# A change to a kernel

A Trainium2 kernel in Tile for eight cores. Each change is traced through the code before it is run; then its result is given, and at the end why.

## The inputs

From the reference program:

~~~python
D_MODEL = 1024
BATCH = 1
SEQ = 256
DEPTH = 1
D_MIX = D_MODEL
N_ATTN_HEADS = 8
ATTN_HEAD_DIM = 64
D_ATTN = N_ATTN_HEADS * ATTN_HEAD_DIM
D_POOL = D_MIX - D_ATTN
POOL_WINDOWS = (2, 4, 8, 16)
N_POOL_GROUPS = len(POOL_WINDOWS)
POOL_GROUP_DIM = D_POOL // N_POOL_GROUPS
D_IN = 3 * D_ATTN + D_POOL
MOBA_BLOCK = 256
MOBA_TOPK = 3
Q_CHUNK = 32
N_MEM = 256
XA_HEADS = 4
XA_HEAD_DIM = D_MODEL // XA_HEADS
D_FF = 2816
MACARON_WEIGHT = 0.5
RMS_EPS = 1e-6
kernel_name = "hybrid_moba_pool_macaron_block"
_drawn_inputs = setup_float32
def setup_float32(seed: int = 0) -> dict:
    key = jax.random.key(0)
    ks = jax.random.split(key, 24)
    def nrm(k, shape, fan_in):
        return jax.random.normal(k, shape, jnp.float32) * fan_in ** -0.5
    def gain(k, shape):
        return 1.0 + 0.1 * jax.random.normal(k, shape, jnp.float32)
    L = DEPTH
    return {
        "x": jax.random.normal(ks[0], (BATCH, SEQ, D_MODEL), jnp.float32),
        "mem": jax.random.normal(ks[1], (BATCH, N_MEM, D_MODEL), jnp.float32),
        "ffn1_pre_g": gain(ks[2], (L, D_MODEL)),
        "ffn1_w_gate": nrm(ks[3], (L, D_MODEL, D_FF), D_MODEL),
        "ffn1_w_up": nrm(ks[4], (L, D_MODEL, D_FF), D_MODEL),
        "ffn1_w_down": nrm(ks[5], (L, D_FF, D_MODEL), D_FF),
        "ffn1_post_g": gain(ks[6], (L, D_MODEL)),
        "mix_pre_g": gain(ks[7], (L, D_MODEL)),
        "w_in": nrm(ks[8], (L, D_MODEL, D_IN), D_MODEL),
        "pool_w": nrm(ks[9], (L, N_POOL_GROUPS, POOL_GROUP_DIM, POOL_GROUP_DIM), POOL_GROUP_DIM),
        "pool_scale": gain(ks[10], (L, D_POOL)),
        "w_out": nrm(ks[11], (L, D_MIX, D_MODEL), D_MIX),
        "mix_post_g": gain(ks[12], (L, D_MODEL)),
        "xa_pre_g": gain(ks[13], (L, D_MODEL)),
        "mem_g": gain(ks[14], (L, D_MODEL)),
        "xa_wq": nrm(ks[15], (L, D_MODEL, XA_HEADS * XA_HEAD_DIM), D_MODEL),
        "xa_wkv": nrm(ks[16], (L, D_MODEL, 2 * XA_HEADS * XA_HEAD_DIM), D_MODEL),
        "xa_wo": nrm(ks[17], (L, XA_HEADS * XA_HEAD_DIM, D_MODEL), XA_HEADS * XA_HEAD_DIM),
        "xa_post_g": gain(ks[18], (L, D_MODEL)),
        "ffn2_pre_g": gain(ks[19], (L, D_MODEL)),
        "ffn2_w_gate": nrm(ks[20], (L, D_MODEL, D_FF), D_MODEL),
        "ffn2_w_up": nrm(ks[21], (L, D_MODEL, D_FF), D_MODEL),
        "ffn2_w_down": nrm(ks[22], (L, D_FF, D_MODEL), D_FF),
        "ffn2_post_g": gain(ks[23], (L, D_MODEL)),
    }
def setup_float32(seed=0):
    import zlib
    import numpy as np
    out = dict(_drawn_inputs(seed))
    spreads = {}
    factors = {}
    for name, (base, spread) in spreads.items():
        noise = np.random.default_rng([zlib.crc32(name.encode()), seed]).standard_normal(out[name].shape)
        drawn = base * np.exp(spread * noise) if base else spread * noise
        out[name] = __import__('jax').numpy.asarray(drawn.astype(out[name].dtype))
    for name, factor in factors.items():
        out[name] = (out[name] * factor).astype(out[name].dtype)
    return out
def setup_inputs():
    return {k: jnp.asarray(v).astype(jnp.bfloat16) for k, v in setup_float32(0).items()}
~~~

## The kernel

This version passes the check below.

~~~python
import numpy as np
import ml_dtypes
import concourse.bass as bass
from concourse import mybir
from concourse.masks import make_identity
BF = mybir.dt.bfloat16
F32 = mybir.dt.float32
ALU = mybir.AluOpType
ACT = mybir.ActivationFunctionType
AX = mybir.AxisListType
EPS = 1e-6
C8 = ("core_a", "core_b", "hbm")
C4 = ("core_a", "core_b")
FW = (128, 128, 96)
NH, TW, OW = 2, 128, 16
def input_shard_spec():
    return {
        "ffn1_w_gate": (None, None, C8),
        "ffn1_w_up": (None, None, C8),
        "ffn1_w_down": (None, C8, None),
        "ffn2_w_gate": (None, None, C8),
        "ffn2_w_up": (None, None, C8),
        "ffn2_w_down": (None, C8, None),
        "pool_w": (None, C4, None, "hbm"),
        "pool_scale": (None, C8),
        "xa_wq": (None, None, C4),
        "xa_wo": (None, C4, None),
    }
def _tables():
    s = np.arange(256)[:, None]
    t = np.arange(256)[None, :]
    pool = np.zeros((8, 256, 256), np.float32)
    for c in range(8):
        w = (2, 4, 8, 16)[c // 2]
        inside = (s <= t) & (s > t - w)
        pool[c] = np.where(inside, 1.0 / np.minimum(t + 1, w), 0.0) - (s == t)
    bias = np.zeros((8, 256, 256), np.float32)
    q, k = s, t
    for h in range(8):
        slope = 2.0 ** (-(h + 1))
        bias[h] = np.where(k <= q, -slope * (q - k), -1e30)
    return pool.astype(ml_dtypes.bfloat16), bias.astype(ml_dtypes.bfloat16)
def kernel(tc, ins, outs):
    nc = tc.nc
    V, S, T, G = nc.vector, nc.scalar, nc.tensor, nc.gpsimd
    pool_np, bias_np = _tables()
    pool_tab = nc.inline_tensor(pool_np.reshape(8 * 256, 256), name="pooltab")
    bias_tab = nc.inline_tensor(bias_np.reshape(8 * 256, 256), name="biastab")
    blk_np = (np.kron(np.eye(16), np.ones((4, 4))) / 1024).astype(ml_dtypes.bfloat16)
    blk_tab = nc.inline_tensor(blk_np, name="blktab")
    pid = nc.partition_id()
    SYNC = mybir.DependencyInfo(mybir.DependencyClass.Sync, mybir.DependencyReason.DATA)
    ET = mybir.EngineType
    H = range(2)
    with (
        tc.sbuf_pool(name="w", bufs=1) as wp,
        tc.sbuf_pool(name="a", bufs=1) as ap_,
        tc.sbuf_pool(name="t", bufs=4) as tp,
        tc.psum_pool(name="ps", bufs=1) as pp,
    ):
        def bank(shape, dt=F32):
            return pp.tile(shape, dt, name="bank", tag="bank", bufs=7)
        first = {}
        def mm(tile, out, lhsT, rhs, stop):
            f = first.get(id(tile))
            i = T.matmul(out, lhsT=lhsT, rhs=rhs, start=f is None, stop=stop, skip_group_check=True)
            if f is None:
                first[id(tile)] = (i, tile)
            return i
        def rbuf(name, f, dt=BF):
            return ap_.tile([128, 8, f], dt, name=name)
        bufs = {}
        for h in H:
            for n in ("ag0", "ag2"):
                bufs[n, h] = rbuf(f"{n}_{h}", 128)
            for n in ("a2a0", "a2a1", "a2a3"):
                for c in H:
                    bufs[n, h, c] = rbuf(f"{n}_{h}_{c}", 64)
            bufs["ago", h] = ap_.tile([64, 8, 256], BF, name=f"ago_{h}")
            for n in ("rb1", "rb3"):
                bufs[n, h] = rbuf(f"{n}_{h}", OW, F32)
        xin = ap_.tile([128, 2, 8, 128], BF, name="xin")
        rin = ap_.tile([128, 2, 8, OW], F32, name="rin")
        for h in H:
            bufs["ag1", h] = xin[:, h]
            bufs["rb2", h] = rin[:, h]
        for c in H:
            bufs["a2a2", c] = rbuf(f"a2a2_{c}", 64)
        keys = list(bufs)
        def full(b):
            return b if isinstance(b, bass.AP) else b[:]
        trig = {}
        with (
            tc.collective(replica_groups=[list(range(8))], shared_outs=[full(bufs[k]) for k in keys], sems=len(keys)) as cc,
            tc.manual_schedule(engines={ET.PE, ET.DVE, ET.Activation, ET.SP, ET.Pool}),
        ):
            sem = dict(zip(keys, cc.sems))
            def send(key, src, **pattern):
                d = full(bufs[key])
                inc = cc.remote_dma_broadcast_einops(d, src, remote_sem=sem[key], **pattern)
                for i in reversed(nc.cur_bb.bb.instructions):
                    if "Hostgen" in type(i).__name__:
                        trig[key] = i
                        break
                cc.wait_inc(sem[key], inc, acquire=[d])
                return bufs[key]
            def gather(key, src):
                return send(key, src, repeat="R p f -> S p R f")
            def alltoall(key, src):
                return send(key, src, rearrange="R p S f -> S p R f")
            x_tm = wp.tile([128, 2, 1024], BF, name="x_tm")
            ident = wp.tile([128, 128], BF, name="ident")
            g1row = wp.tile([8, 128], BF, name="g1row")
            xo_tm = wp.tile([32, 1024], BF, name="xo_tm")
            S.preload_act_table_set("natural_log_exp_and_others")
            make_identity(nc, ident[:])
            S.dma_start(out=g1row[:], in_=ins["ffn1_pre_g"][0].rearrange("(r c) -> r c", r=8))
            xv = ins["x"][0].rearrange("(a p) d -> p a d", p=128)
            for q in range(2):
                nc.sync.dma_start(out=x_tm[:, 0, 512 * q : 512 * q + 512], in_=xv[:, 0, 512 * q : 512 * q + 512])
            zero = wp.tile([128, 512], BF, name="zero")
            V.memset(zero[:], 0.0)
            psrow = wp.tile([1, 128], BF, name="psrow")
            V.memset(psrow[:], 0.0)
            grow = wp.tile([64, 128], BF, name="grow")
            gnames = ["ffn1_post_g", "mix_pre_g", "mix_post_g", "xa_pre_g", "xa_post_g", "ffn2_pre_g", "ffn2_post_g", "mem_g"]
            for i, n in enumerate(gnames):
                G.dma_start(out=grow[8 * i : 8 * i + 8, :], in_=ins[n][0].rearrange("(r c) -> r c", r=8))
            G.dma_start(out=psrow[:, 64:128], in_=ins["pool_scale"][:, :])
            def ld(out, in_, after=None):
                i = nc.sync.dma_start(out=out, in_=in_)
                if after is not None:
                    tc.add_manual_dep(i.ins, after.name, SYNC, reason="pace")
                return i
            def load_gu(n, step, after=None, mid=None):
                wg = wp.tile([128, 8, 352], BF, name=f"wg{n}")
                wu = wp.tile([128, 8, 352], BF, name=f"wu{n}")
                gv = ins[f"ffn{n}_w_gate"][0].rearrange("(k p) f -> p k f", p=128)
                uv = ins[f"ffn{n}_w_up"][0].rearrange("(k p) f -> p k f", p=128)
                for k in range(0, 8, step):
                    ld(wg[:, k : k + step, :], gv[:, k : k + step, :], after)
                    ld(wu[:, k : k + step, :], uv[:, k : k + step, :], after)
                    if mid is not None and k == 0:
                        mid()
                return wg, wu
            def load_d(n, after=None):
                wd = wp.tile([128, 3, 1024], BF, name=f"wd{n}")
                dv = ins[f"ffn{n}_w_down"][0]
                for i, fw in enumerate(FW):
                    ld(wd[0:fw, i, :], dv[i * 128 : i * 128 + fw, :], after)
                    if n == 1 and i < 2:
                        ld(m_tm[:, i, :], ins["mem"][0][i * 128 : i * 128 + 128, :])
                return wd
            m_tm = wp.tile([128, 2, 1024], BF, name="m_tm")
            wg1, wu1 = load_gu(1, 2, None, lambda: nc.sync.dma_start(out=x_tm[:, 1, :], in_=xv[:, 1, :]))
            wd1 = load_d(1)
            for h in H:
                S.dma_start(out=xo_tm[16 * h : 16 * h + 16, :], in_=ins["x"][0][bass.ds(pid * 16 + h * 128, 16), :])
            bias = wp.tile([128, 2, 256], BF, name="bias")
            ptab = wp.tile([128, 2, 256], BF, name="ptab")
            pw = wp.tile([128, 64], BF, name="pw")
            wo1 = wp.tile([128, 1024], BF, name="wo1")
            wk_ = wp.tile([128, 8, 256], BF, name="wk_")
            wv_ = wp.tile([128, 8, 256], BF, name="wv_")
            wq = wp.tile([128, 8, 256], BF, name="wq")
            wo = wp.tile([128, 2, 1024], BF, name="wo")
            def load_bias(after):
                ld(bias[:], bias_tab[bass.ds(pid * 256, 256), :].rearrange("(a p) t -> p a t", p=128), after)
            def load_ptab(after):
                ld(ptab[:], pool_tab[bass.ds(pid * 256, 256), :].rearrange("(a p) t -> p a t", p=128), after)
                ld(pw[:], ins["pool_w"][0, 0], after)
            def load_wout(after):
                wov = ins["w_out"][0]
                ld(wo1[0:64, :], wov[bass.ds(pid * 64, 64), :], after)
                ld(wo1[64:128, :], wov[bass.ds(pid * 64 + 512, 64), :], after)
            def load_kv(after):
                kvv = ins["xa_wkv"][0].rearrange("(k p) n -> p k n", p=128)
                for w, off in ((wk_, 0), (wv_, 1024)):
                    for k in (0, 4):
                        ld(w[:, k : k + 4, :], kvv[:, k : k + 4, bass.ds((pid // 2) * 256 + off, 256)], after)
            def load_q(after, ks):
                v = ins["xa_wq"][0].rearrange("(k p) n -> p k n", p=128)
                for k in ks:
                    ld(wq[:, k : k + 4, :], v[:, k : k + 4, :], after)
            def load_o(after, aa):
                for a in aa:
                    ld(wo[:, a, :], ins["xa_wo"][0][a * 128 : a * 128 + 128, :], after)
            wi = ins["w_in"][0].rearrange("(k p) n -> p k n", p=128)
            wqk = wp.tile([128, 8, 128], BF, name="wqk")
            wvp = wp.tile([128, 8, 192], BF, name="wvp")
            ld(wqk[:, :, 0:64], wi[:, :, bass.ds(pid * 64, 64)])
            ld(wqk[:, :, 64:128], wi[:, :, bass.ds(pid * 64 + 512, 64)])
            def load_v(after):
                ld(wvp[:, :, 0:64], wi[:, :, bass.ds(pid * 64 + 1024, 64)], after)
            def load_p(after):
                for k in (0, 4):
                    ld(wvp[:, k : k + 4, 64:192], wi[:, k : k + 4, bass.ds((pid // 2) * 128 + 1536, 128)], after)
            load_v(None)
            load_p(None)
            gp3 = wp.tile([64, 2, 128], F32, name="gp3")
            gp3b = wp.tile([64, 256], BF, name="gp3b")
            blkb = wp.tile([64, 64], BF, name="blkb")
            blk = wp.tile([64, 64], F32, name="blk")
            ld(gp3b[:], ins["ffn2_post_g"][0].rearrange("(k d) -> k d", k=4).unsqueeze(0).to_broadcast([16, 4, 256]))
            ld(blkb[:], blk_tab[:, :])
            onesm = wp.tile([128, 128], BF, name="onesm")
            V.memset(onesm[:], 1.0 / 1024)
            ones = wp.tile([128, 128], BF, name="ones")
            V.memset(ones[:], 1.0)
            onef = wp.tile([1, 1], F32, name="onef")
            V.memset(onef[:], 1.0)
            epst = wp.tile([128, 1], F32, name="epst")
            V.memset(epst[:], EPS)
            wps = pp.tile([128, 512], F32, name="warm", tag="warm", bufs=1)
            def warm(n, cols=256):
                for _ in range(n):
                    T.matmul(wps[:, 0:cols], lhsT=zero[:, 0:128], rhs=zero[:, 0:cols], start=True, stop=True, skip_group_check=True)
            SETS = {"exp": "natural_log_exp_and_others", "silu": "silu_and_others"}
            tab = {"kind": "exp"}
            def use_table(kind):
                S.preload_act_table_set(SETS[kind])
                tab["kind"] = kind
            def phase(kind, i):
                assert tab["kind"] == kind
            def rsqrt(out, in_):
                l = tp.tile(list(in_.shape), F32, name="lnt")
                phase("exp", S.activation(l[:], in_, ACT.Ln, bias=epst[0 : in_.shape[0], :]))
                phase("exp", S.activation(out, l[:], ACT.Exp, scale=-0.5))
            warm(15)
            gps = bank([128, 8], BF)
            T.transpose(gps[:], g1row[:], ident[0:8, 0:8])
            g1 = wp.tile([128, 8], F32, name="g1")
            V.tensor_copy(out=g1[:], in_=gps[:])
            xg = ap_.tile([128, 8, 256], BF, name="xg0")
            def x_T(h):
                for q in range(2):
                    ps = bank([128, 4, 128], BF)
                    for k in range(4):
                        T.transpose(ps[:, k, :], x_tm[:, h, (4 * q + k) * 128 : (4 * q + k) * 128 + 128], ident[:])
                    for k in range(0, 4, 2):
                        kk = 4 * q + k
                        V.tensor_tensor(xg[:, kk : kk + 2, h * 128 : h * 128 + 128], ps[:, k : k + 2, :], g1[:, kk : kk + 2].unsqueeze(2).to_broadcast([128, 2, 128]), ALU.mult)
            x_T(0)
            junk = ap_.tile([128, 1024], BF, name="junk")
            dg = ap_.tile([128, 2, 128], BF, name="dg")
            r0 = ap_.tile([128, 2], F32, name="r0")
            ss0 = ap_.tile([128, 2], F32, name="ss0")
            for h in H:
                S.activation(junk[:], x_tm[:, h, :], ACT.Square, scale=1.0 / 32, accum_out=ss0[:, h : h + 1])
            rsqrt(r0[:], ss0[:])
            use_table("silu")
            def x_dg(h):
                V.tensor_scalar(dg[:, h, :], ident[:], r0[:, h : h + 1], None, ALU.mult)
            GI = {n: i for i, n in enumerate(gnames)}
            gt = wp.tile([128, 8, 8], F32, name="gt")
            gg = wp.tile([128, 3, 8], F32, name="gg")
            pscl = wp.tile([128, 1], F32, name="pscl")
            rb0 = ap_.tile([128, 2, 128], F32, name="rb0")
            x0 = ap_.tile([128, 2, 8, OW], F32, name="x0")
            xcur = [x0]
            def gain(n):
                return gt[:, GI[n], :].unsqueeze(2).to_broadcast([128, 8, OW])
            def setup_late():
                ps = bank([128, 512])
                mm(ps, ps[:, 0:256], ones[:], dg[:].rearrange("p h t -> p (h t)"), True)
                mm(ps, ps[:, 256:320], grow[:], ident[0:64, 0:64], True)
                mm(ps, ps[:, 320:321], psrow[:], ident[0:1, 0:1], True)
                V.tensor_copy(out=rb0[:].rearrange("p h t -> p (h t)"), in_=ps[:, 0:256])
                V.tensor_copy(out=gt[:].rearrange("p a b -> p (a b)"), in_=ps[:, 256:320])
                V.tensor_copy(out=pscl[:], in_=ps[:, 320:321])
                xs = wps[:, 256:512].rearrange("p (k t) -> p k t", k=8)
                for k in range(8):
                    T.matmul(xs[:, k, :], lhsT=xo_tm[:, k * 128 : k * 128 + 128], rhs=ident[0:32, 0:32], start=True, stop=True, skip_group_check=True)
                V.tensor_copy(out=x0[:].rearrange("p h k t -> p k h t"), in_=xs.rearrange("p k (h t) -> p k h t", h=2))
                V.tensor_scalar(gt[:, GI["ffn1_post_g"], :], gt[:, GI["ffn1_post_g"], :], 0.5, None, ALU.mult)
                for i in range(3):
                    V.tensor_tensor(gg[:, i, :], gt[:, 2 * i, :], gt[:, 2 * i + 1, :], ALU.mult)
            def gate_up(tile, acc, i, u, k, rhs, wg, wu):
                fw = FW[i]
                mm(tile, acc[0:fw, u, :], (wg, wu)[u][:, k, i * 128 : i * 128 + fw], rhs, k == 7)
            class Hid:
                def __init__(s, n, h, acc, rb):
                    s.t = ap_.tile([128, 3, TW], BF, name=f"hid{n}_{h}")
                    s.acc, s.rb, s.gu, s.sg = acc, rb, {}, {}
                def a(s, i):
                    fw = FW[i]
                    s.gu[i] = tp.tile([128, 2, TW], BF, name="gu")
                    V.tensor_tensor(s.gu[i][0:fw], s.acc(i)[0:fw], s.rb[0:fw].unsqueeze(1).to_broadcast([fw, 2, TW]), ALU.mult)
                    s.sg[i] = tp.tile([128, TW], BF, name="sg")
                    phase("silu", S.activation(s.sg[i][0:fw], s.gu[i][0:fw, 0, :], ACT.Silu))
                def b(s, i):
                    fw = FW[i]
                    V.tensor_tensor(s.t[0:fw, i, :], s.sg[i][0:fw], s.gu[i][0:fw, 1, :], ALU.mult)
            class Part:
                def __init__(s, name, key, last=False):
                    s.key, s.last = key, last
                    s.order = (0, 2, 4, 6, 1, 3, 5, 7) if last else range(8)
                    s.t = ap_.tile([128, 2, 8, 4 * OW], BF, name=f"part{name}")
                    s.ps = [bank([128, 2, TW]) for _ in range(4)]
                    s.ev, s.r = [], []
                def mm(s, q, lhs, rhs, first_, last):
                    for j in range(2):
                        T.matmul(s.ps[q][:, j, :], lhsT=lhs(s.order[2 * q + j]), rhs=rhs, start=first_ and j == 0, stop=last, skip_group_check=True)
                def run(s, lhs, rhs, n, eng="vsvs", imajor=False):
                    if imajor:
                        for i in range(n - 1):
                            for q in range(4):
                                s.mm(q, lambda k: lhs(i, k), rhs(i), i == 0, False)
                    for q in range(4):
                        for i in range(n - 1 if imajor else 0, n):
                            s.mm(q, lambda k: lhs(i, k), rhs(i), i == 0, i == n - 1)
                    if eng:
                        s.drain(eng)
                def drain(s, eng):
                    for q in range(4):
                        s.evac(q, eng[q])
                        if q % 2:
                            s.send(q // 2)
                def send(s, c):
                    s.r.append(alltoall((*s.key, c), s.t[:, c]))
                def evac(s, q, e):
                    pat = "p s (t k) -> p k s t" if s.last else "p s (k t) -> p k s t"
                    j = 2 * (q % 2)
                    o = s.t[:, q // 2].rearrange(pat, k=4)[:, j : j + 2]
                    i_ = s.ps[q][:].rearrange("p k (s t) -> p k s t", s=8)
                    if e == "v":
                        s.ev.append(V.tensor_copy(out=o, in_=i_).ins)
                    else:
                        s.ev.append(S.activation(o, i_, ACT.Copy).ins)
            def down(p, hid, wd, **kw):
                p.run(lambda i, k: wd[0 : FW[i], i, k * 128 : k * 128 + 128], lambda i: hid.t[0 : FW[i], i, :], 3, **kw)
            def bc(r):
                return r.unsqueeze(1).to_broadcast([128, 8, OW])
            class Post:
                def __init__(s, n, h, gpost, gnext):
                    s.n, s.h, s.gpost, s.gnext = n, h, gpost, gnext
                    s.x = xcur[n][:, h]
                    if h == 0:
                        xcur.append(ap_.tile([128, 2, 8, OW], F32, name=f"x{n + 1}"))
                    s.xn = xcur[n + 1][:, h]
                def pre(s):
                    s.xgn = ap_.tile([128, 8, OW], F32, name=f"xgn{s.n}_{s.h}")
                    s.st = ap_.tile([128, 8, 4, OW], BF, name=f"st{s.n}_{s.h}")
                    s.rf = ap_.tile([128, 3, OW], F32, name=f"rf{s.n}_{s.h}")
                    G.tensor_tensor(s.xgn[:], s.x, gain(s.gnext), ALU.mult)
                    G.tensor_tensor(s.st[:, :, 3, :], s.x, s.x, ALU.mult)
                    G.memset(s.rf[:, 2, :], 1.0)
                def sum(s, d, c):
                    if c == 0:
                        s.ps = bank([128, 8, OW])
                    for r in range(8):
                        mm(s.ps, s.ps[:, 4 * c : 4 * c + 4, :].rearrange("p k t -> p (k t)"), ident[:], d[c][:, r, :], r == 7)
                def sq(s, e="s"):
                    if e == "v":
                        s.y = tp.tile([128, 8, OW], F32, name="y")
                        V.tensor_copy(out=s.y[:], in_=s.ps[:])
                        V.tensor_tensor(s.st[:, :, 0, :], s.y[:], s.y[:], ALU.mult)
                    else:
                        S.activation(s.st[:, :, 0, :], s.ps[:], ACT.Square)
                def wa(s):
                    s.a = ap_.tile([128, 8, OW], F32, name=f"pa{s.n}_{s.h}")
                    V.tensor_tensor(s.a[:], s.ps[:], gain(s.gpost), ALU.mult)
                    G.tensor_tensor(s.st[:, :, 2, :], s.a[:], s.a[:], ALU.mult)
                def wan(s):
                    s.an = tp.tile([128, 8, OW], F32, name="pan")
                    V.tensor_tensor(s.an[:], s.ps[:], gg[:, s.n, :].unsqueeze(2).to_broadcast([128, 8, OW]), ALU.mult)
                def wax(s):
                    V.scalar_tensor_tensor(s.st[:, :, 1, :], s.a[:], 2.0, s.x, ALU.mult, ALU.mult)
                def st1(s):
                    s.sp = bank([128, OW])
                    for k in range(8):
                        T.matmul(s.sp[:], lhsT=onesm[:], rhs=s.st[:, k, 0, :], start=k == 0, stop=k == 7)
                def ln1(s):
                    s.l = tp.tile([128, OW], F32, name="lnt")
                    phase("exp", S.activation(s.l[:], s.sp[:], ACT.Ln, bias=epst[:]))
                def ex1(s):
                    phase("exp", S.activation(s.rf[:, 0, :], s.l[:], ACT.Exp, scale=-0.5))
                def ex2(s):
                    phase("exp", S.activation(s.rf[:, 1, :], s.l[:], ACT.Exp, scale=-1.0))
                def anrf(s):
                    V.tensor_tensor(s.an[:], s.an[:], bc(s.rf[:, 0, :]), ALU.mult)
                def xgo(s):
                    xgo = ap_.tile([128, OW, 8], BF, name=f"xgo{s.n}_{s.h}")
                    s.xi = V.tensor_tensor(xgo[:].rearrange("p t k -> p k t"), s.an[:], s.xgn[:], ALU.add)
                    gather((f"ag{s.n}", s.h), xgo[:].rearrange("p t k -> p (t k)"))
                def st2(s):
                    s.sp2 = bank([128, 3, OW])
                    for k in range(8):
                        T.matmul(s.sp2[:].rearrange("p c t -> p (c t)"), lhsT=onesm[:], rhs=s.st[:, k, 1:4, :].rearrange("p c t -> p (c t)"), start=k == 0, stop=k == 7)
                def m(s):
                    s.mt = tp.tile([128, 3, OW], F32, name="m")
                    V.tensor_tensor(s.mt[:], s.rf[:], s.sp2[:], ALU.mult)
                def red(s):
                    s.u = tp.tile([128, OW], F32, name="u")
                    V.tensor_reduce(s.u[:], s.mt[:].rearrange("p c t -> p t c"), AX.X, ALU.add)
                def clamp(s):
                    V.tensor_scalar(s.u[:], s.u[:], 0.0, None, ALU.max)
                def lnb(s):
                    s.l2 = tp.tile([128, OW], F32, name="lnt")
                    s.li = S.activation(s.l2[:], s.u[:], ACT.Ln, bias=epst[:])
                    phase("exp", s.li)
                def exb(s):
                    rb = ap_.tile([128, OW], F32, name=f"rbo{s.n + 1}_{s.h}")
                    phase("exp", S.activation(rb[:], s.l2[:], ACT.Exp, scale=-0.5))
                    gather((f"rb{s.n + 1}", s.h), rb[:])
                def x1(s):
                    G.tensor_tensor(s.a[:], s.a[:], bc(s.rf[:, 0, :]), ALU.mult)
                    G.tensor_tensor(s.xn, s.a[:], s.x, ALU.add)
            def nop(): pass
            def staggered(A, B, pa, pb, f, ea="s"):
                A.sum(pa, 0); A.sum(pa, 1); A.sq(ea); A.wa(); A.wan(); A.wax(); f[0](); A.st1(); A.ln1(); A.ex1(); A.ex2(); B.sum(pb, 0); B.sum(pb, 1); B.sq(); f[1]()
                A.anrf(); A.st2(); B.wa(); A.xgo(); A.m(); B.wan(); A.red(); B.wax(); f[2]()
                B.st1(); B.ln1(); B.ex1(); B.anrf(); A.clamp(); A.lnb(); B.ex2(); A.exb(); f[3](); B.xgo(); B.st2(); B.m(); B.red(); B.clamp()
                B.lnb(); B.exb(); f[4]()
            def together(A, B, p, f):
                ps = bank([128, 8, 2, OW])
                for c in H:
                    for r in range(8):
                        mm(ps, ps[:, 4 * c : 4 * c + 4, :, r % 2 * 8 : r % 2 * 8 + 8].rearrange("p k h t -> p (k h) t"), ident[:], p[c][:, r, :], r > 5)
                A.ps, B.ps = ps[:, :, 0, :], ps[:, :, 1, :]
                A.sq(); B.sq(); A.wa(); f[0](); A.st1(); A.wan(); A.ln1(); B.st1(); B.wa(); A.ex1(); B.ln1(); B.ex1(); A.ex2(); B.ex2(); B.wan()
                f[1]()
                A.anrf(); A.xgo(); B.anrf(); A.wax(); B.xgo(); B.wax(); A.st2(); B.st2(); A.m(); A.red(); B.m(); A.clamp(); B.red(); B.clamp(); f[2]()
                A.lnb(); B.lnb(); A.exb(); B.exb()
            class Last:
                def __init__(s, h):
                    s.h = h
                    s.x = xcur[3][:, h]
                def pre(s):
                    v = s.x.rearrange("p (k e) t -> p e t k", e=2)
                    s.hi = tp.tile([128, 2, OW, 4], BF, name="xhi")
                    s.lo = tp.tile([128, 2, OW, 4], BF, name="xlo")
                    V.tensor_copy(out=s.hi[:], in_=v)
                    V.tensor_tensor(s.lo[:], v, s.hi[:], ALU.subtract)
                    s.a = tp.tile([64, 2, 128], F32, name="la")
                    s.ss = tp.tile([64, 2], F32, name="lss")
                def pre2(s):
                    ps = bank([64, 2, 128])
                    for e in range(2):
                        for i, w in enumerate((s.hi, s.lo)):
                            mm(ps, ps[:, e, :], w[:, e].rearrange("p t k -> p (t k)"), ident[:], i == 1)
                    s.xt = ps
                def sum(s, e, d):
                    ps = bank([64, 128])
                    for r in range(8):
                        T.matmul(ps[:], lhsT=d[e][:, r, :], rhs=ident[:], start=r == 0, stop=r == 7)
                    S.activation(junk[0:64, 0:128], ps[:], ACT.Square, accum_out=s.ss[:, e : e + 1])
                    V.tensor_tensor(s.a[:, e, :], ps[:], gp3[:, e, :], ALU.mult)
                def stat(s, e):
                    if e == 0:
                        s.sp = bank([64, 1])
                    T.matmul(s.sp[:], lhsT=blk[:], rhs=s.ss[:, e : e + 1], start=e == 0, stop=e == 1)
                def rf(s):
                    s.r = tp.tile([64, 1], F32, name="lrf")
                    rsqrt(s.r[:], s.sp[:])
                def fin(s):
                    rf = s.r
                    ot = ap_.tile([64, 256], BF, name=f"ot{s.h}")
                    V.scalar_tensor_tensor(ot[:], s.a[:].rearrange("p e d -> p (e d)"), rf[:], s.xt[:].rearrange("p e d -> p (e d)"), ALU.mult, ALU.add)
                    s.o = gather(("ago", s.h), ot[:])
            def gk(key):
                d = bufs[key][:].rearrange("p r (t k) -> p (r t) k", k=8)
                return lambda k: d[:, :, k]
            mT = ap_.tile([128, 8, 256], BF, name="mT")
            xkT = ap_.tile([128, 2, 256], BF, name="xkT")
            xvT = ap_.tile([128, 2, 256], BF, name="xvT")
            xvo = ap_.tile([128, 2, 1024], BF, name="xvo")
            rm = ap_.tile([128, 2], F32, name="rm")
            dgm = ap_.tile([128, 2, 128], BF, name="dgm")
            rmb = ap_.tile([128, 256], F32, name="rmb")
            sm = ap_.tile([128, 2], F32, name="sm")
            def mem_sq(a):
                S.activation(junk[:], m_tm[:, a, :], ACT.Square, scale=1.0 / 32, accum_out=sm[:, a : a + 1])
            def mem_r():
                rsqrt(rm[:], sm[:])
            def mem_dg():
                for a in range(2):
                    G.tensor_scalar(dgm[:, a, :], ident[:], rm[:, a : a + 1], None, ALU.mult)
            def mem_rb():
                ps = bank([128, 256])
                T.matmul(ps[:], lhsT=ones[:], rhs=dgm[:].rearrange("p h t -> p (h t)"), start=True, stop=True)
                mps["rb"] = ps
            def mem_cp():
                S.activation(rmb[:], mps["rb"][:], ACT.Copy)
            def mem_T(a, q):
                ps = bank([128, 4, 128], BF)
                for k in range(4):
                    T.transpose(ps[:, k, :], m_tm[:, a, (4 * q + k) * 128 : (4 * q + k) * 128 + 128], ident[:])
                mps[a, q] = ps
            mps = {}
            def mem_ev(a, q, ks=(0, 2), e="v"):
                ps = mps[a, q]
                for k in ks:
                    kk = 4 * q + k
                    if e == "s":
                        for kk in (kk, kk + 1):
                            S.activation(mT[:, kk, a * 128 : a * 128 + 128], ps[:, kk - 4 * q, :], ACT.Copy, scale=gt[:, GI["mem_g"], kk : kk + 1])
                        continue
                    V.tensor_tensor(mT[:, kk : kk + 2, a * 128 : a * 128 + 128], ps[:, k : k + 2, :],
                                    gt[:, GI["mem_g"], kk : kk + 2].unsqueeze(2).to_broadcast([128, 2, 128]), ALU.mult)
            kvps = [None] * 4
            def kv_steps():
                for g in range(4):
                    kvps[g] = bank([128, 256])
                    c = slice(g % 2 * 128, g % 2 * 128 + 128)
                    for a in ((slice(0, 128), slice(128, 256)) if g == 0 else (slice(0, 256),)):
                        for k in range(8):
                            mm(kvps[g], kvps[g][:, a], (wk_, wv_)[g // 2][:, k, c], mT[:, k, a], k == 7)
                            yield
            def kv_ev(g):
                if g < 2:
                    V.tensor_tensor(xkT[:, g, :], kvps[g][:], rmb[:], ALU.mult)
                else:
                    S.activation(xvT[:, g - 2, :], kvps[g][:], ACT.Copy)
            def vo(mc, n):
                ps = bank([128, 512])
                for dc in range(2):
                    T.matmul(ps[:], lhsT=xvT[:, dc, mc * 128 : mc * 128 + 128], rhs=wo[:, dc, n * 512 : n * 512 + 512], start=dc == 0, stop=dc == 1)
                vops[mc, n] = ps
            vops = {}
            def vo_ev(mc, n, e="s"):
                if e == "v":
                    V.tensor_scalar(xvo[:, mc, n * 512 : n * 512 + 512], vops[mc, n][:], rm[:, mc : mc + 1], None, ALU.mult)
                    return
                S.activation(xvo[:, mc, n * 512 : n * 512 + 512], vops[mc, n][:], ACT.Copy, scale=rm[:, mc : mc + 1])
            kv = kv_steps()
            def fill(n):
                for i in range(n):
                    if next(kv, 0) == 0:
                        break
            kT = ap_.tile([64, 256], BF, name="kT")
            vp = ap_.tile([128, 2, 192], BF, name="vp")
            mixo = [ap_.tile([128, TW], BF, name=f"mixo{h}") for h in H]
            class Mix:
                def __init__(s, h):
                    s.h = h
                    s.rhs = gk(("ag0", h))
                    s.rb = bufs["rb1", h][:].rearrange("p r t -> p (r t)")
                def qk(s):
                    h = s.h
                    aqk = bank([128, TW])
                    for k in range(8):
                        T.matmul(aqk[:], lhsT=wqk[:, k, :], rhs=s.rhs(k), start=k == 0, stop=k == 7)
                    s.aqk = aqk
                def qk_ev(s):
                    h, aqk = s.h, s.aqk
                    s.qT = tp.tile([64, TW], BF, name="qT")
                    V.tensor_tensor(kT[:, h * TW : h * TW + TW], aqk[64:128, :], s.rb[64:128, :], ALU.mult)
                    V.scalar_tensor_tensor(s.qT[:], aqk[0:64, :], 0.125, s.rb[0:64, :], ALU.mult, ALU.mult)
                def vp(s):
                    h = s.h
                    avp = bank([128, 192])
                    for k in range(8):
                        T.matmul(avp[:], lhsT=s.rhs(k), rhs=wvp[:, k, :], start=k == 0, stop=k == 7)
                    s.avp = avp
                def rp(s):
                    rp = bank([128, 1])
                    T.matmul(rp[:], lhsT=s.rb[0:1, :], rhs=onef[:], start=True, stop=True)
                    s.rc = tp.tile([128, 1], F32, name="rc")
                    V.tensor_copy(out=s.rc[:], in_=rp[:])
                def vp_ev(s):
                    S.activation(vp[:, s.h, :], s.avp[:], ACT.Copy, scale=s.rc[:])
                def score(s):
                    h, n = s.h, TW * (s.h + 1)
                    sps = bank([128, 256])
                    T.matmul(sps[:, 0:n], lhsT=s.qT[:], rhs=kT[:, 0:n], start=True, stop=True)
                    s.sc = tp.tile([128, 256], F32, name="sc")
                    V.tensor_tensor(s.sc[:, 0:n], sps[:, 0:n], bias[:, h, 0:n], ALU.add)
                def smax(s):
                    n = TW * (s.h + 1)
                    s.mx = tp.tile([128, 1], F32, name="mx")
                    V.tensor_reduce(s.mx[:], s.sc[:, 0:n], AX.X, ALU.max, negate=True)
                def soft(s):
                    n = TW * (s.h + 1)
                    ex = tp.tile([128, 256], BF, name="ex")
                    zz = tp.tile([128, 1], F32, name="zz")
                    phase("exp", S.activation(ex[:, 0:n], s.sc[:, 0:n], ACT.Exp, bias=s.mx[:], accum_out=zz[:]))
                    s.ex, s.zz = ex, zz
                def rz(s):
                    s.zi = tp.tile([128, 1], F32, name="rz")
                    V.reciprocal(s.zi[:], s.zz[:])
                def norm(s):
                    n = TW * (s.h + 1)
                    s.pr = tp.tile([128, 256], BF, name="pr")
                    V.tensor_scalar(s.pr[:, 0:n], s.ex[:, 0:n], s.zi[:], None, ALU.mult)
                def av(s):
                    h = s.h
                    ptp = bank([128, 2, 128], BF)
                    for b in range(h + 1):
                        T.transpose(ptp[:, b, :], s.pr[:, b * 128 : b * 128 + 128], ident[:])
                    pT = tp.tile([128, 2, 128], BF, name="pT")
                    V.tensor_copy(out=pT[:, 0 : h + 1, :], in_=ptp[:, 0 : h + 1, :])
                    s.pT = pT
                def o(s):
                    h = s.h
                    ops_ = bank([64, TW])
                    for b in range(h + 1):
                        T.matmul(ops_[:], lhsT=vp[:, b, 0:64], rhs=s.pT[:, b, :], start=b == 0, stop=b == h)
                    V.tensor_copy(out=mixo[h][0:64, :], in_=ops_[:])
                def pool1(s):
                    h = s.h
                    dps = bank([128, TW])
                    for b in range(h + 1):
                        T.matmul(dps[:], lhsT=vp[:, b, 64:192], rhs=ptab[:, b, h * TW : h * TW + TW], start=b == 0, stop=b == h)
                    s.dT = tp.tile([128, TW], BF, name="dT")
                    S.activation(s.dT[:], dps[:], ACT.Copy)
                def pool2(s):
                    yps = bank([128, TW])
                    T.matmul(yps[64:128, :], lhsT=pw[:], rhs=s.dT[:], start=True, stop=True)
                    S.activation(mixo[s.h][64:128, :], yps[64:128, :], ACT.Copy, scale=pscl[64:128, :])
                def out(s, eng, qs=range(4)):
                    if 0 in qs:
                        s.p = Part(f"m{s.h}", ("a2a1", s.h))
                    for q in qs:
                        s.p.mm(q, lambda k: wo1[:, k * 128 : k * 128 + 128], mixo[s.h][:], True, True)
                    if eng:
                        s.p.drain(eng)
            aqs = []
            def cross_q(h):
                if h == 0:
                    aqs.append(bank([128, 2, 128]))
                aq, j = aqs[0], pid % 2
                xh = xin[:].rearrange("p h r (u t k) -> p h r u t k", u=2, k=8)
                for k in range(8):
                    for dc in range(2):
                        mm(aq, aq[:, dc, :].rearrange("p (r h t) -> p r h t", h=2, t=8)[:, :, h, :], wq[:, k, dc * 128 : dc * 128 + 128], xh[:, h, :, bass.ds(j, 1), :, k].rearrange("p r u t -> p r (u t)"), k == 7)
            def cross():
                j = pid % 2
                rh = ap_.tile([128, 128], F32, name="rh")
                cross_q(1)
                vo(0, 0); vo_ev(0, 0)
                aq = aqs[0]
                V.tensor_copy(out=rh[:].rearrange("p (r h t) -> p r h t", h=2, t=8), in_=rin[:].rearrange("p h r (u t) -> p r h u t", u=2)[:, :, :, bass.ds(j, 1), :].rearrange("p r h u t -> p r h (u t)"))
                xq = ap_.tile([128, 2, 128], BF, name="xq")
                V.scalar_tensor_tensor(xq[:], aq[:], 1.0 / 16, rh[:].unsqueeze(1).to_broadcast([128, 2, 128]), ALU.mult, ALU.mult)
                sps = bank([128, 256])
                for dc in range(2):
                    T.matmul(sps[:], lhsT=xq[:, dc, :], rhs=xkT[:, dc, :], start=dc == 0, stop=dc == 1)
                vo(1, 0); vo(0, 1); vo(1, 1)
                mx = tp.tile([128, 1], F32, name="mx")
                V.tensor_reduce(mx[:], sps[:], AX.X, ALU.max, negate=True)
                ex = tp.tile([128, 256], BF, name="ex")
                zz = tp.tile([128, 1], F32, name="zz")
                phase("exp", S.activation(ex[:], sps[:], ACT.Exp, bias=mx[:], accum_out=zz[:]))
                vo_ev(1, 0); vo_ev(0, 1)
                rz = tp.tile([128, 1], F32, name="rz")
                V.reciprocal(rz[:], zz[:])
                pr = tp.tile([128, 256], BF, name="pr")
                V.tensor_scalar(pr[:], ex[:], rz[:], None, ALU.mult)
                vo_ev(1, 1)
                ptp = bank([128, 2, 128], BF)
                for b in range(2):
                    T.transpose(ptp[:, b, :], pr[:, b * 128 : b * 128 + 128], ident[:])
                pT = tp.tile([128, 2, 128], BF, name="pT")
                V.tensor_copy(out=pT[:], in_=ptp[:])
                p = Part("x", ("a2a2",))
                p.run(lambda i, k: xvo[:, i, k * 128 : k * 128 + 128], lambda i: pT[:, i, :], 2)
                return p.r
            def store(h, o):
                nc.sync.dma_start(out=outs[0][0, h * 128 : h * 128 + 128, :].rearrange("(r t) (k d) -> (t k) r d", r=8, k=4), in_=o[:])
            acc01, acc2_ = {}, {}
            def accs1(h):
                acc01[h] = bank([128, 2, 2, TW])
                acc2_[h] = bank([128, 2, TW])
            def ffn1(h, j):
                for u in range(2):
                    for k in (2 * j, 2 * j + 1):
                        for i in range(3):
                            t = acc01[h] if i < 2 else acc2_[h]
                            gate_up(t, t[:, i] if i < 2 else t[:], i, u, k, xg[:, k, h * TW : h * TW + TW], wg1, wu1)
            accs1(0)
            ffn1(0, 0); x_T(1); accs1(1); x_dg(0); x_dg(1); ffn1(1, 0); ffn1(0, 1); ffn1(1, 1); ffn1(0, 2)
            setup_late()
            ffn1(0, 3)
            A, B = (Hid(1, h, (lambda i, h=h: acc01[h][:, i] if i < 2 else acc2_[h][:]), rb0[:, h]) for h in H)
            A.a(0); A.a(1); A.a(2); A.b(0); A.b(1); A.b(2)
            ffn1(1, 2); ffn1(1, 3)
            mem_sq(0)
            B.a(0); B.a(1); B.a(2); B.b(0); B.b(1); B.b(2)
            PA = Part("f1_0", ("a2a0", 0))
            down(PA, A, wd1, eng="svsv", imajor=True)
            RA, RB = (Post(0, h, "ffn1_post_g", "mix_pre_g") for h in H)
            RA.pre(); RB.pre()
            PB = Part("f1_1", ("a2a0", 1))
            down(PB, B, wd1, imajor=True)
            use_table("exp")
            load_bias(PB.ev[0])
            load_ptab(PB.ev[0])
            load_wout(PB.ev[0])
            MA, MB = Mix(0), Mix(1)
            A, B = RA, RB
            mem_T(0, 0); mem_T(0, 1); mem_ev(0, 0)
            def f2():
                mem_T(1, 0)
            def f3():
                warm(2)
            def f4():
                MA.qk()
                mem_sq(1); mem_ev(0, 1)
            staggered(A, B, PA.r, PB.r, [nop, nop, f2, f3, f4], "v")
            load_kv(B.li.ins)
            load_q(B.li.ins, (0, 4))
            A.x1(); B.x1()
            A1, B1 = (Post(1, h, "mix_post_g", "xa_pre_g") for h in H)
            A1.pre(); B1.pre()
            MA.vp(); mem_T(1, 1); MA.qk_ev(); MA.rp(); MA.score(); MA.vp_ev(); MB.qk(); MA.smax(); MA.soft(); MB.vp(); MB.qk_ev(); mem_r(); mem_dg()
            MA.rz(); mem_ev(1, 0, (0,)); MB.score(); mem_ev(1, 1, (0,), "s"); MA.norm(); MB.smax(); MA.pool1(); mem_ev(1, 1, (2,), "s"); warm(4); MA.av(); MB.rp(); MB.soft(); MA.pool2(); MA.o(); MB.vp_ev(); fill(8)
            MB.rz(); MB.norm(); MA.out(None, (0, 1)); MA.p.evac(0, "s"); MA.p.evac(1, "s"); MA.p.send(0); mem_ev(1, 0, (2,)); MB.av(); MB.pool1(); MA.out(None, (2, 3)); fill(4); MA.p.evac(2, "v"); MB.pool2(); MB.o(); MA.p.evac(3, "v"); MA.p.send(1)
            fill(6); MB.out("svsv"); mem_rb(); mem_cp()
            load_o(MB.p.ev[3], (0, 1))
            A, B = A1, B1
            pa, pb = MA.p.r, MB.p.r
            A.sum(pa, 0); fill(2); kv_ev(0); A.sum(pa, 1); A.sq(); A.wa(); fill(2); A.wan(); A.st1(); A.ln1(); A.ex1(); A.wax(); B.sum(pb, 0); A.ex2()
            B.sum(pb, 1); A.anrf(); A.xgo(); B.sq(); B.wa(); fill(4); B.wan(); B.st1(); B.ln1(); B.ex1(); A.st2(); B.wax(); A.m(); B.ex2(); B.anrf(); A.red(); B.xgo()
            fill(5); A.clamp(); A.lnb(); A.exb(); B.st2(); B.m(); B.red(); B.clamp(); kv_ev(1); fill(4); cross_q(0); B.lnb(); B.exb(); kv_ev(2); fill(32); kv_ev(3)
            A.x1(); B.x1()
            A, B = (Post(2, h, "xa_post_g", "ffn2_pre_g") for h in H)
            A.pre(); B.pre()
            wg2, wu2 = load_gu(2, 2, B1.li.ins)
            xr = cross()
            warm(10)
            together(A, B, xr, [lambda: warm(1), lambda: warm(7), lambda: warm(1)])
            wd2 = load_d(2, trig["ag2", 1])
            A.x1(); B.x1()
            use_table("silu")
            L = [Last(h) for h in H]
            V.tensor_copy(out=blk[:], in_=blkb[:])
            V.tensor_scalar(gp3[:].rearrange("p e d -> p (e d)"), gp3b[:], 0.5, None, ALU.mult)
            hs = []
            for h in H:
                rhs = gk(("ag2", h))
                acc2 = [bank([128, 2, TW]) for _ in FW]
                hs.append(Hid(2, h, (lambda i, a=acc2: a[i][:]), bufs["rb3", h][:].rearrange("p r t -> p (r t)")))
                for i in range(3):
                    for u in range(2):
                        for k in range(8):
                            gate_up(acc2[i], acc2[i], i, u, k, rhs(k), wg2, wu2)
                    if h == 1 and i < 2:
                        L[i].pre()
                    hs[h].a(i)
                    if i:
                        hs[h].b(i - 1)
                hs[h].b(2)
            P = [Part(f"f2_{h}", ("a2a3", h), True) for h in H]
            use_table("exp")
            down(P[0], hs[0], wd2, eng="vvvv")
            down(P[1], hs[1], wd2, eng="svsv")
            L[0].sum(0, P[0].r); L[0].sum(1, P[0].r); L[1].sum(0, P[1].r); L[1].sum(1, P[1].r); L[0].stat(0); L[0].stat(1); L[0].rf(); L[0].pre2(); L[0].fin()
            L[1].stat(0); L[1].pre2(); L[1].stat(1); L[1].rf(); L[1].fin()
            store(0, L[0].o)
            store(1, L[1].o)
~~~

## The check

Each version is built for the chip and then run in the instruction-level simulator with its race detector on. The run must end, and the outputs must be finite and agree with the reference within bounds. A version can fail by a data race, a semaphore race, a deadlock, NaN or inf, wrong values, a read of memory that it has not written, or a refusal by the build. The simulator fills memory that was never written with NaN and refuses most reads of bytes that still belong to an earlier tile. Tile gives a tile its slot at its first write; tiles of one tag take their slots in the order in which the code first writes them, while other ready work may be reordered; a deadlock over slots is found when the kernel is built. The race detector takes semaphore waits and drains, with what follows from them, as order. Queue order serves between TensorE's matmuls and transposes, except in the row-tile case below; on another engine it does not order a compute instruction's write after an earlier compute instruction's read, whatever the distance. It also counts as data races, when nothing orders them, two engines on one PSUM bank and 32-partition quadrant, reads included; two matmuls from different row tiles of one tiling mode into one bank and quadrant; and two Pool instructions in which different Q7 cores both read or both write the same 16 partitions, the cores being counted from each operand's start partition. A wait on an engine's compute instruction covers its earlier compute instructions. Most reads of SBUF or PSUM bytes last written under another tensor's name are refused, padding included.

## Change 1, to the kernel above

~~~diff
--- before.py
+++ after.py
@@ -2,6 +2,7 @@
 import ml_dtypes
 import concourse.bass as bass
 from concourse import mybir
+from concourse.libnrt import PhysicalAddress, get_dma_mask_from_physical, logical_to_physical_core_id
 from concourse.masks import make_identity
 BF = mybir.dt.bfloat16
 F32 = mybir.dt.float32
@@ -106,6 +107,18 @@
                 return bufs[key]
             def gather(key, src):
                 return send(key, src, repeat="R p f -> S p R f")
+            def collect(key, src):
+                d = full(bufs[key])
+                for arm in tc.SwitchCoreId([ET.Pool], n=256):
+                    r = arm.logical % 8
+                    phys = [logical_to_physical_core_id(arm.logical - r + i, arm.node_id_4, trn_type="TRN2") for i in range(8)]
+                    pa = PhysicalAddress.from_phys(phys[0])
+                    masks = [get_dma_mask_from_physical(p, phys[0]) for p in phys]
+                    assert phys[r] == arm.pa.phys
+                    cc.remote_dma(d[:, r, :], src, remote_sem=sem[key], pid=pa.pnc, routing_id=pa.rid, dma_engine_mask=masks[r])
+                    if r == 0:
+                        cc.wait_inc(sem[key], sum(bin(m).count("1") for m in masks), acquire=[d])
+                return bufs[key]
             def alltoall(key, src):
                 return send(key, src, rearrange="R p S f -> S p R f")
             x_tm = wp.tile([128, 2, 1024], BF, name="x_tm")
@@ -457,7 +470,7 @@
                     rf = s.r
                     ot = ap_.tile([64, 256], BF, name=f"ot{s.h}")
                     V.scalar_tensor_tensor(ot[:], s.a[:].rearrange("p e d -> p (e d)"), rf[:], s.xt[:].rearrange("p e d -> p (e d)"), ALU.mult, ALU.add)
-                    s.o = gather(("ago", s.h), ot[:])
+                    s.o = collect(("ago", s.h), ot[:])
             def gk(key):
                 d = bufs[key][:].rearrange("p r (t k) -> p (r t) k", k=8)
                 return lambda k: d[:, :, k]
~~~

### Trace

1. Hunks in order.
   - Hunk 1 imports `PhysicalAddress`, `get_dma_mask_from_physical` and `logical_to_physical_core_id`.
   - Hunk 2 adds `collect(key, src)`. It is a Pool switch over 256 core ids with a `cc.remote_dma` into `d[:, r, :]` in each arm, and a `cc.wait_inc` only in arms with `r == 0`. It touches a buffer `bufs[key]` and its semaphore `sem[key]`.
   - Hunk 3 replaces `gather` by `collect` in `Last.fin`, for keys `("ago", 0)` and `("ago", 1)`. No pool tag, PSUM bank or shape is changed.

2. Hunk 1 has names only. All three are used in `collect`: `phys` is built from `logical_to_physical_core_id`, `pa` from `PhysicalAddress.from_phys`, and `masks` from `get_dma_mask_from_physical`. Their bodies are not printed.

3. Shapes in `collect`. `bufs["ago", h]` is `ap_.tile([64, 8, 256], BF)`. `d[:, r, :]` is [64, 256], and `src` is `ot[:]`, also [64, 256] BF. Each row is 256 × 2 = 512 bytes, so both sides agree and partition order is unchanged. The old pattern `repeat="R p f -> S p R f"` placed sender R's data at slot R of the axis of size 8. Slot `r` is the sender's own index in the new form, so the layout in core 0's buffer matches what `store` reads with `r=8`.

4. Which arm runs where, by hand for one group.
   - Logical 0: `r = 0`, `phys` covers logical 0 to 7, the destination is `phys[0]`, and the write goes to slot 0. This arm also waits.
   - Logical 3: `r = 3`, `arm.logical - r + i` again gives 0 to 7. The destination is `phys[0]` again, slot 3, with no wait.
   - Logical 7: slot 7 of core 0, with no wait.
   - Logical 8 (another group): `r = 0`, base 8. This arm is not taken by a launch on cores 0 to 7.

   `pid=pa.pnc` and `routing_id=pa.rid` come from `phys[0]` in every arm. The eight writes therefore fill slots 0 to 7 of one buffer, on core 0, and they are disjoint at 512 bytes each per partition.

5. Could the semaphore count on core 0 be short? Sender `r` uses `masks[r]`, and the waiter sums the set bits of all eight masks. The Trainium skill's DMA page says each participating engine posts its +1 behind its own data, so a sum over all engines names the full arrival if this call posts one per mask bit. The body of `cc.remote_dma` is not printed, so that condition cannot be settled. Because the wait is for the whole sum, no subset of senders can meet it if the per-bit count holds. Each h has its own key, and `sems=len(keys)` gives each key its own semaphore, so the two halves cannot fill each other's count.

6. Does the source hold? `ot` is written by `V.scalar_tensor_tensor(ot[:], ...)` before `collect` and is named `ot{s.h}`, so the two halves use separate tiles. Nothing rewrites either tile. The remote read has no later writer to collide with.

7. Does the removal of `send` lose something else? `send` also records `trig[key]`. The only reader is `load_d(2, trig["ag2", 1])`, whose key still goes through `gather`. Losing the `ago` entries costs nothing.

8. Is the write into core 0's buffer ordered with local accesses there? The only other access to `ago` is `store`. On core 0 that follows `cc.wait_inc(..., acquire=[d])`, which declares `d`. Tile generates the edge from the acquirer to the SP DMA. How it treats an acquire inside a switch arm is not printed. The printed declaration names the whole of `d`, and that is the range `store` reads.

9. Now the reader on the other cores. The last lines are `store(0, L[0].o)` and `store(1, L[1].o)`, and `s.o` is `bufs[key]` returned from `collect`. `store` is `nc.sync.dma_start(out=outs[0][0, ...], in_=o[:])`. There is no core test around it, so all eight cores execute it.

   Who writes `ago` on core 3 before that read?
   - The old gather broadcast to every receiver, so each core got eight slots and waited for them.
   - The new code sends only to `phys[0]`; core 3's own `remote_dma` also writes into core 0, not locally.
   - No memset of `ago` exists.
   - The tile is unique by name in pool `a` with `bufs=1`, and it serves no earlier purpose.

   Thus on core 3 nothing has written `ago_0` or `ago_1`, and no wait precedes the read, because the wait lies under `if r == 0`.

10. Following the numbers on core 3: `o[:]` spans 64 partitions × 8 × 256 BF, 4096 bytes per partition, all never written. The DMA copies 64 × 4096 = 262144 bytes of that into half of `outs[0]`, for each h. The same happens on cores 1 to 7, while core 0 stores the right 256 × 1024 values. No schedule changes this, since no writer exists on those cores.

11. Does a printed line confine the result to core 0? `input_shard_spec` speaks of inputs only, and no output spec is printed. Whether the comparison takes core 0's copy alone is not shown. Even so, the read itself takes place on seven cores, and a read of memory the version has not written counts as a failure on its own. Were it only carried along, the NaN fill would sit in those cores' outputs.

12. Weighing. The layout and the per-half semaphores on core 0 are consistent with the printed code. The per-bit count and the switch's acquire depend on unseen bodies. The certain fault is step 9: seven cores run `store` on an `ago` buffer that no one fills. The forecast is a read of never-written memory, met at `store(0, L[0].o)` on cores 1 to 7. The main doubt is that only core 0's output is examined and an unwritten DMA source is tolerated, in which case it would pass; the next is that it is reported as NaN in an output.

Verdict before the run: it reads memory that it has not written, or goes out of bounds (chance of passing: 38 in 100).

### Result

The version read memory that it had not written, or went out of bounds.

~~~text
concourse.bass_interp.WorkerFailure: Worker process crashed during simulation: 2 (exit code 1), 3 (exit code 1), 5 (exit code 1), 6 (exit code 1), 8 (exit code 1)
Worker 2 raised RuntimeError: Attempt to read data for sbuf tensor ago_0_121 (id: 14) accessed memory that's uninitialized
(The other workers' errors are in this exception's `raised`, and on stderr.)
~~~

## Trying a fix

Step 9 of the trace found this fault. The message shows worker 2 reading `ago_0_121`, the buffer that `store(0, L[0].o)` copies out; only the core at `phys[0]` is ever sent those bytes. The store has to run in the receiving arm alone, for both halves.

~~~diff
--- before.py
+++ after.py
@@ -119,4 +119,5 @@
                     if r == 0:
                         cc.wait_inc(sem[key], sum(bin(m).count("1") for m in masks), acquire=[d])
+                        store(key[1], bufs[key])
                 return bufs[key]
             def alltoall(key, src):
@@ -671,5 +672,5 @@
                 return p.r
             def store(h, o):
-                nc.sync.dma_start(out=outs[0][0, h * 128 : h * 128 + 128, :].rearrange("(r t) (k d) -> (t k) r d", r=8, k=4), in_=o[:])
+                G.dma_start(out=outs[0][0, h * 128 : h * 128 + 128, :].rearrange("(r t) (k d) -> (t k) r d", r=8, k=4), in_=o[:])
             acc01, acc2_ = {}, {}
             def accs1(h):
@@ -761,4 +762,2 @@
             L[0].sum(0, P[0].r); L[0].sum(1, P[0].r); L[1].sum(0, P[1].r); L[1].sum(1, P[1].r); L[0].stat(0); L[0].stat(1); L[0].rf(); L[0].pre2(); L[0].fin()
             L[1].stat(0); L[1].pre2(); L[1].stat(1); L[1].rf(); L[1].fin()
-            store(0, L[0].o)
-            store(1, L[1].o)
~~~

The store now stands behind the acquire in arms with `r == 0`, on the Pool queue that the switch already covers, so no other core reads `ago`. Inside the arm it waits for that arm's count. The new risks are that the outputs of cores 1 to 7 are compared too, that a local DMA in a switch arm is refused, or that the mask count, hidden so far, is wrong. A pass is somewhat more likely than not. Chance of passing: 60 in 100.

The patched version passed the check.

The pass confirms that a store kept to the receiving arm has its data; it was not run on a chip. The patch cures the fault and keeps the collection to one core. It gives up the SP queue: on that core the first half's store, with its wait, stands on Pool ahead of the second half's send. The run tested the move into the arm and the change of queue together, so the need for the latter is not proven.

## Why change 1 failed

The deciding rule, that a read of memory the version has not written fails, comes from the check's text. Before the change `gather` pushed to all eight cores, and each declared its count with an acquire of the buffer, so every `store` had data behind it. On a chip (not run) the changed version's seven other cores would copy stale SBUF bytes into outputs that the check ignores, which matters only to a caller that uses them.

The trace in hindsight. Step 9 decided it, supported by step 10's 64 × 4096 = 262144 bytes, which recounts correctly. One clause of step 9 is false: "no wait precedes the read, because the wait lies under `if r == 0`". The join pads the other arms up to the largest count, so `store` after it waits for a count that brings no data. Step 4's "This arm also waits" is also false: `cc.wait_inc` by default only declares a count and executes nothing. Steps 5 and 8 rested on unseen bodies; the patched version's pass bears out that the mask sum and the acquire inside an arm serve on the first core. It also settles step 11's doubt: the seven other cores store nothing and the check still passes, so their copies are not compared. The message settles step 12's doubt about a tolerated DMA source: it is refused.

To carry over. When a broadcast to all cores is replaced by a send to one, list every core that still reads its copy of the receive buffer and find what writes that copy, be it the core itself or a peer's send; a wait that the join pads on the other arms brings no data.
